# A change to a kernel

A Trainium2 kernel in Tile. Each change is traced through the code before it is run; then its result is given, and at the end why.

## The inputs

From the reference program:

~~~python
D_MODEL = 1024
BATCH = 1
SEQ = 256
DEPTH = 1
GRID_W = 64
CTX_LEN = 256
ATTN_WIDTH = 512
N_HEADS = 8
N_KV_HEADS = 2
HEAD_DIM = ATTN_WIDTH // N_HEADS
KV_REP = N_HEADS // N_KV_HEADS
KV_WIDTH = N_KV_HEADS * HEAD_DIM
CONV_WIDTH = D_MODEL - ATTN_WIDTH
CONV_HEADS = 8
CONV_K = 3
MIX_WIDTH = ATTN_WIDTH + CONV_WIDTH
IN_COLS = ATTN_WIDTH + 2 * KV_WIDTH + 3 * CONV_WIDTH
ROPE_THETA = 10000.0
ROPE_AXIS_DIM = HEAD_DIM // 2
ROPE_FREQS = ROPE_AXIS_DIM // 2
Q_BLOCK = 128
N_GROUPS = 4
EXPERTS_PER_GROUP = 8
N_EXPERTS = N_GROUPS * EXPERTS_PER_GROUP
TOP_K = 2
D_EXPERT = 768
MOE_BLOCK = 128
N_MOD = 6
EPS = 1e-6
N_META = 16
CHUNK = 128
PAD = CHUNK - N_META
RET_HEADS = 4
RET_DK = D_MODEL // RET_HEADS
RET_DV = 2 * RET_DK
SB_HEADS = D_MODEL // 64
SB_DH = 64
D_FF = -(-8 * D_MODEL // (3 * 256)) * 256
ROPE_BASE = 10000.0
NORM_EPS = 1e-6
GN_EPS = 1e-5
PROJ_WIDTH = sum(PROJ_SPLIT)
_drawn_inputs = setup_inputs
def setup_inputs(seed=0):
    out = dict(first_inputs(seed))
    for name, value in second_inputs(seed + 1).items():
        if name != "x":
            out[name + "_2"] = value
    return out
def setup_inputs(seed=0):
    import zlib
    import numpy as np
    out = dict(_drawn_inputs(seed))
    spreads = {}
    factors = {'norm1_g': 3.33,
     'q_norm_g': 8.0,
     'k_norm_g': 6.264,
     'attn_out_g': 4.248,
     'conv_out_g': 7.474,
     'norm2_g': 3.214,
     'norm_mix_post_2': 3.342,
     'norm_ffn_pre_2': 3.456,
     'norm_ffn_post_2': 4.617}
    for name, (base, spread) in spreads.items():
        noise = np.random.default_rng([zlib.crc32(name.encode()), seed]).standard_normal(out[name].shape)
        drawn = base * np.exp(spread * noise) if base else spread * noise
        out[name] = __import__('jax').numpy.asarray(drawn.astype(out[name].dtype))
    for name, factor in factors.items():
        out[name] = (out[name] * factor).astype(out[name].dtype)
    return out
~~~

## The kernel

This version passes the check below. Parts that the changes do not touch are left out, as marked.

~~~python
import math
from contextlib import ExitStack
import numpy as np
import concourse.bass as bass
import concourse.tile as tile
from concourse import mybir
from concourse._compat import with_exitstack
F32 = mybir.dt.float32
F32R = mybir.dt.float32r
BF = mybir.dt.bfloat16
AF = mybir.ActivationFunctionType
ALU = mybir.AluOpType
AX = mybir.AxisListType
PSUM = bass.MemoryType.PSUM
D = 1024
NE = 32
DE = 768
CAP = 32
EPS = 1e-6
GN_EPS = 1e-5
# ... lines 21 to 27 stand in the diff
    if at is None:
        sd, ss = sum(map(cost, dense)), sum(map(cost, steps))
        at, i, cd, cs = [], 0, cost(dense[0]), 0.0
        for st in steps:
            while i < len(dense) - 1 and cd / sd <= cs / ss:
                i += 1
                cd += cost(dense[i])
            at.append(i)
            cs += cost(st)
    j = 0
    while j < len(steps) and at[j] < 0:
        steps[j]()
        j += 1
    for i, d in enumerate(dense):
        d()
        while j < len(steps) and at[j] <= i:
            steps[j]()
            j += 1
    for st in steps[j:]:
        st()
def costs(c, f):
    f.cost = c
    return f
PK = {
# ... lines 52 to 58 stand in the diff
@with_exitstack
def block_pair_kernel(ctx: ExitStack, tc: tile.TileContext, A, out, dbg=None, stop=None):
    nc = tc.nc
    V, S, T, SP = nc.vector, nc.scalar, nc.tensor, nc.sync
# ... lines 63 to 66 left out
    const = ctx.enter_context(tc.tile_pool(name="const", bufs=1))
    mid_stack = ctx.enter_context(ExitStack())
    raw = ctx.enter_context(tc.tile_pool(name="raw", bufs=RB))
    hlp = [None, PIECE]
    PO = nc.gpsimd
    cnt = [0]
    def nm(s):
        cnt[0] += 1
        return f"{s}_{cnt[0]}"
    extra = {"pool": None, "n": 0}
    def load_raw(src, n=RN):
        pool = raw
        if extra["pool"]:
            pool = extra["pool"] if extra["n"] % (RB + RB2) >= RB else raw
            extra["n"] += 1
        t = pool.tile([128, RN], F32, tag="raw", name=nm("raw"))
        SP.dma_start(t[:, :n], src)
        return t[:, :n]
    def kview(ap, k):
        return ap.rearrange("p (k n) -> p k n", k=k)
    def split_w(ap, shape):
        n = int(np.prod(shape))
        h = hlp[0].tile([128, hlp[1]], F32R, tag="wh", name=nm("wh"))
        l = hlp[0].tile([128, hlp[1]], F32R, tag="wl", name=nm("wl"))
        hv, lv = h[:, :n], l[:, :n]
        if len(shape) == 2:
            hv, lv = kview(hv, shape[0]), kview(lv, shape[0])
        S.activation(hv, ap, AF.Copy)
        V.tensor_sub(lv, ap, hv)
        return hv, lv
# ... lines 97 to 101 left out
        for p, sh in PK[name]:
# ... lines 103 to 108 left out
    def rms_scale(pool, ss, m, n, P=128, eps=EPS):
# ... lines 110 to 112 left out
        t = pool.tile([P, m], F32, tag=f"rms_t{m}", name=nm("rt"), bufs=bf)
        V.tensor_scalar(v, ss, 1.0 / n, eps, op0=ALU.mult, op1=ALU.add)
        S.activation(t, v, AF.Ln)
        S.activation(r, t, AF.Exp, scale=-0.5)
        V.tensor_mul(t, r, r)
        V.tensor_mul(t, t, v)
        V.tensor_scalar(t, t, -0.5, 1.5, op0=ALU.mult, op1=ALU.add)
        V.tensor_mul(r, r, t)
        return r
# ... lines 122 to 129 stand in the diff
    gt2b = mid.tile([128, D], F32, tag="gt2b", name="gt2b")
    pkc = pk_load("pk_c", mid, PO)
    ss2 = mid.tile([128, 2], F32, tag="ss2", name="ss2")
    def t8(name):
        return mid.tile([128, 8, 256], F32, tag="T8", name=name, bufs=2)
    with ExitStack() as p1:
        big = p1.enter_context(tc.tile_pool(name="big", bufs=1, side="right"))
        sm = p1.enter_context(tc.tile_pool(name="sm", bufs=2, side="right"))
        hlp[:] = [p1.enter_context(tc.tile_pool(name="hl1", bufs=2, side="right")), PIECE]
        pq = p1.enter_context(tc.tile_pool(name="pq", bufs=8, space=PSUM))
        def bank(shape):
            t = pq.tile([128, 512], F32, tag="pq", name=nm("pq"))
            v = t[:shape[0], :int(np.prod(shape[1:]))]
            return kview(v, shape[1]) if len(shape) == 3 else v
        sc = sm.tile([128, 8, 2], F32, tag="sc", name="sc")
        S.activation(sc, cc, AF.Exp, scale=-1.0)
        V.tensor_scalar(sc, sc, 1.0, None, op0=ALU.add)
        V.reciprocal(sc, sc)
        cst = sm.tile([128, 8, 32], F32, tag="cst", name="cst", bufs=1)
        V.memset(cst, 0.0)
        V.tensor_mul(cst[:, :, 0:2], sc, cc)
        x_raw = {}
        def load_tok(src, name, keep):
            for t in range(2):
                xt = keep[:, t, :]
# ... lines 155 to 194 stand in the diff
                xnT[name] = t8("T" + name)
            dst, xt = xnT[name], x_raw[name, t]
            xn = sm.tile([128, D], F32, tag="xn", name=nm("xn"), bufs=1)
            ss = sm.tile([128, 1], F32, tag="ss", name=nm("ss"))
            S.activation(xn, xt, AF.Square, accum_out=ss)
            r = rms_scale(sm, ss, 1, D)
            V.tensor_scalar(xn, xt, r, None, op0=ALU.mult)
            xv = xn.rearrange("p (q j) -> p j q", j=8)
            for g in range(2):
                pt = bank([128, 4, 128])
                for j in range(4):
                    T.transpose(pt[:, j], xv[:, 4 * g + j], ident)
# ... lines 207 to 261 stand in the diff
                                         (hL["x"], wh, False, kk == 7)):
                        T.matmul(qk_ps[t], a[:, kk, tk], w[:, 0:512], start=st, stop=sp)
                        T.matmul(kv_ps[t], a[:, kk, tk], w[:, 512:768], start=st, stop=sp)
                    for a, w, st, sp in ((hH["c"], wh, kk == 0, False), (hH["c"], wl, False, False),
                                         (hL["c"], wh, False, kk == 7)):
                        T.matmul(kvc_ps[t], a[:, kk, tk], w[:, 512:768], start=st, stop=sp)
# ... lines 268 to 272 left out
        ssq = sm.tile([128, 24], F32, tag="ssq", name="ssq")
# ... lines 274 to 311 left out
        def k_T():
            pt = bank([128, 4, 128])
# ... lines 314 to 318 left out
        def q_T(t):
            def f():
                pt = bank([128, 4, 128])
                for b in range(4):
                    T.transpose(pt[:, b], qs[:, t, b * 128:(b + 1) * 128], ident)
                S.activation(qT[:, :, t * 128:(t + 1) * 128], pt, AF.Copy)
            return f
        cw, cog, aog, selh, selhT = (pkb[n] for n in ("conv_w", "conv_out_g", "attn_out_g", "selh", "selhT"))
        cv = big.tile([128, 4, 256], F32, tag="cv", name="cv")
# ... lines 328 to 331 left out
        def conv_unit(ch, w3):
            def f():
# ... lines 334 to 336 left out
                wh, wl = split_w(cvt["rv"][:, :, w3 * 128:(w3 + 1) * 128], (8, 128))
# ... lines 338 to 355 left out
        mHL = {}
        def head_sq(src, name):
            prs[name] = bank([8, 256])
            for b in range(4):
                sq = sm.tile([128, 256], F32, tag="cvq", name=nm("cvq"), bufs=1)
                S.activation(sq, src[:, b], AF.Square)
                T.matmul(prs[name], selh[:, b], sq, start=(b == 0), stop=(b == 3))
        def head_r(name):
            prs[name] = rms_scale(sm, prs[name], 256, 1, P=8)
        def head_norm(src, name, g, b0, b):
            if not mHL:
                mHL["H"] = big.tile([128, 8, 256], F32R, tag="Hc", name="mH")
                mHL["L"] = big.tile([128, 8, 256], F32R, tag="Lc", name="mL")
            mH, mL = mHL["H"], mHL["L"]
            pb = bank([128, 256])
            T.matmul(pb, selhT[:8, b], prs[name], start=True, stop=True)
            V.scalar_tensor_tensor(src[:, b], src[:, b], g[:, b:b + 1], pb, op0=ALU.mult, op1=ALU.mult)
            S.activation(mH[:, b0 + b], src[:, b], AF.Copy)
            V.tensor_sub(mL[:, b0 + b], src[:, b], mH[:, b0 + b])
        at = {}
        def sm_S(g, t, i):
            def f():
# ... lines 378 to 380 left out
                mx = sm.tile([128, 1], F32, tag="mx", name=nm("mx"), bufs=3)
# ... lines 382 to 391 left out
        def sm_T(g, t, i):
            def f():
                if i == 0:
                    at[g, t] = t8(nm("PT")).rearrange("p a n -> p (a n)").rearrange("p (b i q) -> p b i q", b=4, i=4)
                Pt = at[g, t, i]
                pt = bank([128, 4, 128])
                for b in range(4):
                    T.transpose(pt[:, b], Pt[:, b * 128:(b + 1) * 128], ident)
                if i % 2:
                    S.activation(at[g, t][:, :, i], pt, AF.Copy)
                else:
                    V.tensor_copy(at[g, t][:, :, i], pt)
            return f
        def sm_V(t):
            def f():
                if "aT" not in at:
                    at["aT"] = big.tile([128, 4, 256], F32, tag="qs", name="aT")
                po = bank([128, 4, 128])
                for b in range(4):
                    for g in range(2):
                        gp = slice(g * 64, (g + 1) * 64)
                        T.matmul(po[gp], vs[:, b, gp], at[g, t][:, b], start=(b == 0), stop=(b == 3),
                                 tile_position=(0, 64 * g))
                S.activation(at["aT"][:, :, t * 128:(t + 1) * 128], po, AF.Copy)
# ... lines 416 to 431 stand in the diff
        for n, hd in enumerate(heads + [None, None]):
            if hd:
                steps.append(sm_S(*hd))
            if n >= 2:
                hp = heads[n - 2]
                steps.append(sm_T(*hp))
                if hp[0] == 1 and hp[2] == 3:
# ... lines 439 to 471 stand in the diff
                V.tensor_mul(tm, pss[2 * t + n], gt1b[:, cs])
# ... lines 473 to 478 stand in the diff
    ps = moe_stack.enter_context(tc.tile_pool(name="ps", bufs=1, space=PSUM))
    def ps_(shape, n, bufs):
        t = ps.tile([128, n], F32, tag=f"ps{n}", name=nm("ps"), bufs=bufs)
        v = t[:shape[0], :int(np.prod(shape[1:]))]
        return kview(v, shape[1]) if len(shape) == 3 else v
    def ps1(shape):
        return ps_(shape, 512, 4)
    def ps2(shape):
        return ps_(shape, 1024, 2)
    W = mo.tile([128, 2, NE], F32, tag="W", name="W")
    W_over = mo.tile([128, 2, NE], F32, tag="W_over", name="W_over")
    cmax = mo.tile([128, 1], mybir.dt.int32, tag="cmax", name="cmax")
    rk2 = mo.tile([128, 2, NE], F32, tag="rk2", name="rk2")
    iom = pkc["iota_m"]
# ... lines 493 to 521 stand in the diff
            return ap[:, :, None].to_broadcast([128, 2, n])
# ... lines 523 to 530 stand in the diff
            V.tensor_tensor(oh, eq, bc(m2, n), op=ALU.is_equal)
            return oh
        gl = lg[:, :, 0:4]
        gm = small([2], "gm")
        ohg = first_max(gl, 4, "g", gm)
        ge = small([2, 4], "ge")
        V.tensor_sub(ge, gl, bc(gm, 4))
        S.activation(ge, ge, AF.Exp)
        gw = small([2], "gw")
        V.tensor_reduce(gw, ge, axis=AX.X, op=ALU.add)
# ... lines 541 to 555 left out
        V.tensor_scalar(w1, p2, 1.0, None, op0=ALU.add)
# ... lines 557 to 570 left out
        rp = ps1([128, 3, NE])
        T.matmul(rp[:, 0], tri, SELb[:, 0], start=True, stop=True)
        T.matmul(rp[:, 1], oneb, SELb[:, 0], start=True, stop=False)
        T.matmul(rp[:, 1], tri, SELb[:, 1], start=False, stop=True)
        T.matmul(rp[:, 2], oneb, SELb[:, 0], start=True, stop=False)
        T.matmul(rp[:, 2], oneb, SELb[:, 1], start=False, stop=True)
        rank = small([2, NE], "rank")
        V.tensor_copy(rank, rp[:, 0:2])
        cm = small([1], "cm")
        V.tensor_reduce(cm, rp[:, 2], axis=AX.X, op=ALU.max)
        V.tensor_copy(cmax, cm)
        V.scalar_tensor_tensor(W_over, rank, float(CAP), W, op0=ALU.is_ge, op1=ALU.mult)
        V.scalar_tensor_tensor(rk2, SEL, -4096.0, rank, op0=ALU.mult, op1=ALU.add)
    dump("W", W)
# ... lines 585 to 590 stand in the diff
        qs_ = slice(4 * q, 4 * q + 4)
        for t in range(2):
            V.tensor_tensor(P[:, t], iom[:, None, :].to_broadcast([128, 4, CAP]),
                            rk2[:, t, qs_, None].to_broadcast([128, 4, CAP]), op=ALU.is_equal)
            V.tensor_tensor(PW[:, t], P[:, t], W[:, t, qs_, None].to_broadcast([128, 4, CAP]), op=ALU.mult)
        px = ps2([128, 8, 128])
        for j in range(8):
# ... lines 598 to 604 stand in the diff
        for t in range(2):
            T.transpose(pw[:, t], PW[:, t].rearrange("p e s -> p (e s)"), ident)
        PWT = mw.tile([128, 2, 128], F32, tag="PWT", name=nm("PWT"), bufs=2)
        S.activation(PWT, pw, AF.Copy)
        return X, PWT
    last_silu = [None]
    def expert_in(X, el, sg, h):
        po = ps1([128, 384])
        for hf in range(2):
            gu = [kview(next_load(), 4) for _ in range(2)]
            for k in range(4):
                kk = 4 * hf + k
                for c in range(4):
                    T.matmul(po[32 * c:32 * c + 32], X[:, kk, el * 32:el * 32 + 32],
                             gu[c // 2][:, k, (c % 2) * 384:(c % 2) * 384 + 384], start=(kk == 0), stop=(kk == 7),
                             tile_position=(0, 32 * c))
# ... lines 621 to 623 left out
    def turn(h):
        hv = h.rearrange("p (q b) -> p b q", b=3)
        pt = ps1([128, 3, 128])
# ... lines 627 to 631 left out
    def expert_out(hT, e, Y):
        po = ps1([128, 256])
        for n in range(2):
            rv = kview(next_load(), 3)
            for b in range(3):
                for c in range(4):
                    T.matmul(po[32 * c:32 * c + 32], hT[:, b, (e % 2) * 64 + n * 32:(e % 2) * 64 + n * 32 + 32],
                             rv[:, b, c * 256:(c + 1) * 256], start=(n == 0 and b == 0), stop=(n == 1 and b == 2),
                             tile_position=(0, 32 * c))
        r0 = (e % 4) * 32
        for c in range(4):
            cs, p = slice(c * 256, (c + 1) * 256), slice(32 * c, 32 * c + 32)
            V.tensor_mul(Y[r0:r0 + 32, cs], po[p], gt2b[p, cs])
    def scatter(PWT, Y):
        for t in range(2):
# ... lines 647 to 649 left out
            V.tensor_add(x_sb[:, t], x_sb[:, t], po.rearrange("p n f -> p (n f)"))
    wg = A["w_gate"].rearrange("e (p j) f -> e p (j f)", j=8)
    wu = A["w_up"].rearrange("e (p j) f -> e p (j f)", j=8)
    wd = A["w_down"].rearrange("e (n p b) f -> e n p (b f)", n=2, b=3)
    chunks = []
    for e in range(NE):
        for hf in range(2):
            chunks += [w[e][:, hf * RN:(hf + 1) * RN] for w in (wg, wu)]
        if e >= 2:
            chunks += [wd[e - 2, n] for n in range(2)]
    chunks += [wd[e, n] for e in (NE - 2, NE - 1) for n in range(2)]
    ahead = []
# ... lines 662 to 675 stand in the diff
        with tc.For_i(0, NE, 1) as e:
            V.tensor_copy(wc[:, :, None], W_over[:, :, bass.ds(e, 1)])
            py = [ps2([128, 2, 512]) for _ in range(2)]
            for b in range(6):
                pg = []
                for w, wt in (("w_gate", wts[0]), ("w_up", wts[1])):
                    wv = kview(wt, 8)
                    SP.dma_start(wv, A[w][bass.ds(e, 1), :, b * 128:(b + 1) * 128]
                                 .rearrange("o (p j) f -> p (o j) f", j=8))
                    po = ps1([128, 256])
                    for k in range(8):
                        T.matmul(po, wv[:, k], xT[:, k], start=(k == 0), stop=(k == 7))
# ... lines 688 to 691 left out
                for t in range(2):
                    for n in range(2):
                        T.matmul(py[t][:, n], hb[:, t * 128:(t + 1) * 128], wts[0][:, n * 512:(n + 1) * 512],
                                 start=(b == 0), stop=(b == 5))
            for t in range(2):
                V.scalar_tensor_tensor(tm, py[t].rearrange("p n f -> p (n f)"), wc[:, t:t + 1], gt2b,
                                       op0=ALU.mult, op1=ALU.mult)
                V.tensor_add(x_sb[:, t], x_sb[:, t], tm)
# ... lines 700 to 702 left out
    def out_unit(e):
        q = e // 4
        expert_out(hTs[e // 2], e, Ys[:, q % 2])
# ... lines 706 to 712 stand in the diff
                    over_capacity()
    for e in range(NE):
        if e % 2 == 0:
            sg = mw.tile([128, 384], F32, tag="sg", name=nm("sg"), bufs=2)
            h = mw.tile([128, 384], F32, tag="h", name=nm("h"), bufs=2)
# ... lines 718 to 732 left out
    s2 = ctx.enter_context(tc.tile_pool(name="s2", bufs=1, reuse_waits="tile"))
    hlp[:] = [ctx.enter_context(tc.tile_pool(name="hl3", bufs=3, reuse_waits="tile")), PIECE]
    pp_pool = ctx.enter_context(tc.tile_pool(name="pp", bufs=8, space=PSUM, reuse_waits="tile"))
# ... lines 736 to 745 left out
    hT = s2.tile([128, 8, 272], F32R, tag="hH", name="h2H")
    hTl = s2.tile([128, 8, 272], F32R, tag="hL", name="h2L")
# ... lines 748 to 752 left out
    def s2_small(m, P=128):
        return s2.tile([128, m], F32, tag=f"s{m}", name=nm("s"), bufs=4)[:P]
    def to_T(xn, P, c0):
        for g in range(2):
            pt = pp([128, 4, P])
            for j in range(4):
                jj = 4 * g + j
# ... lines 760 to 773 left out
    for t in range(2):
# ... lines 775 to 782 left out
        r2 = rms_scale(s2, sa, 1, D)
        V.tensor_mul(r2, r2, r1)
        xn = s2.tile([128, D], F32, tag="junk", name=nm("xn"), bufs=2)
        V.scalar_tensor_tensor(xn, xt, r2, row_b, op0=ALU.mult, op1=ALU.mult)
        to_T(xn, 128, 16 + 128 * t)
        V.tensor_scalar(xt, xt, r1, None, op0=ALU.mult)
    dump("fb", x_sb)
    def proj_T(blk, x0, n, K=8, act=None, po=None):
        aH, aL = act if act else (hT, hTl)
        wh, wl = split_w(blk, (K, 128))
        po = pp([128, n]) if po is None else po
# ... lines 794 to 798 left out
    def proj_tok(blk, n, with_meta):
        po = [pp([128, n]) for _ in range(2)]
        pm = pp([64, n]) if with_meta else None
        def half(hf):
            for q in range(2):
                k0 = 4 * hf + 2 * q
                wh, wl = split_w(blk[:, k0:k0 + 2], (2, n))
                for k in range(2):
                    kk = k0 + k
                    f, l = kk == 0, kk == 7
                    for t in range(2):
                        tk = slice(16 + t * 128, 144 + t * 128)
# ... lines 811 to 813 left out
                    if with_meta:
                        ml = mst[:, kk].rearrange("p a b -> p (a b)")
                        T.matmul(pm, ml, wh[:, k], start=f, stop=False)
                        T.matmul(pm, ml, wl[:, k], start=False, stop=l)
        return po, pm, half
    def sigmoid(dst, src):
        S.activation(dst, src, AF.Exp, scale=-1.0)
        S.activation(dst, dst, AF.Ln, bias=1.0)
        S.activation(dst, dst, AF.Exp, scale=-1.0)
    yret = s2.tile([128, 8, 256], F32, tag="rows", name="yret")
    ysb = s2.tile([128, 8, 256], F32, tag="ysb", name="ysb")
    with ExitStack() as rs:
# ... lines 826 to 831 stand in the diff
            for i, (f0, f1, op) in enumerate(((c, s_, ALU.subtract), (s_, c, ALU.add))):
                t1 = rp.tile([128, 272], F32, tag="rt1", name=nm("rt1"))
                t2 = rp.tile([128, 272], F32, tag="rt2", name=nm("rt2"))
                V.tensor_mul(t1[:, :n], pa, f0)
                V.tensor_mul(t2[:, :n], pb, f1)
                V.tensor_tensor(o[:, i, :n], t1[:, :n], t2[:, :n], op=op)
        def ret_units(h):
            R = {}
            W = A["w_ret"][h]
# ... lines 841 to 863 left out
            def v(i, part):
                def f():
                    if part == 0:
                        R["v"] = proj_tok(tile_(1)[:, :, 128:384] if i == 0 else tile_(2), 256, True)
                    po, pm, half = R["v"]
                    half(part)
                    if part:
                        cs = slice(i * 256, (i + 1) * 256)
                        for t in range(2):
                            S.activation(R["vt"][:, t, cs], po[t], AF.Copy)
                        V.tensor_copy(R["vm"][:, cs], pm[32:64])
                        V.tensor_add(R["vm"][:, cs], R["vm"][:, cs], pm[0:32])
                return f
            def g(i, part):
                def f():
                    if part == 0:
                        R["g"] = proj_tok(tile_(3 + i), 256, False)
                    po, _, half = R["g"]
                    half(part)
                    if part:
                        for t in range(2):
                            d = R["sg"][:, t, i * 256:(i + 1) * 256]
                            sigmoid(d, po[t])
                            V.tensor_mul(d, d, po[t])
# ... lines 888 to 919 left out
                def f():
                    if t == 0:
                        R["yH"] = rp.tile([128, 4, 256], F32R, tag="yrH", name=nm("yrH"))
                        R["yL"] = rp.tile([128, 4, 256], F32R, tag="yrL", name=nm("yrL"))
                    pt = pp([128, 4, 128])
                    for b in range(4):
                        T.transpose(pt[:, b], R["y", t][:, b * 128:(b + 1) * 128], ident)
                    ts_ = slice(t * 128, (t + 1) * 128)
                    S.activation(R["yH"][:, :, ts_], pt, AF.Copy)
                    V.tensor_sub(R["yL"][:, :, ts_], pt, R["yH"][:, :, ts_])
                return f
            def ro(cb):
                def f():
                    if cb % 4 == 0:
                        R["ro"] = kview(load_raw(A["w_ret_out_2"][h, cb // 4], 2048), 4)
                    c0 = (cb % 4) * 128
                    po = proj_T(R["ro"][:, :, c0:c0 + 128], 0, 256, K=4, act=(R["yH"], R["yL"]))
                    if h == 0:
                        S.activation(yret[:, cb], po, AF.Copy)
                    else:
                        V.tensor_add(yret[:, cb], yret[:, cb], po)
# ... lines 941 to 960 left out
                def f():
                    if b == 0:
                        R["q"] = rp.tile([128, 2, 272], F32, tag="q", name=nm("sq"), bufs=2)
                    S.activation(R["q"][:, b, 0:256], proj_T(tile_(0)[:, :, b * 128:b * 128 + 128], 16, 256),
                                 AF.Copy, scale=0.125)
                return f
            def k(b):
                def f():
                    if b == 0:
                        R["k"] = rp.tile([128, 2, 272], F32, tag="k", name=nm("sk"), bufs=2)
                    blk = tile_(1)[:, :, 0:128] if b else tile_(0)[:, :, 256:384]
                    S.activation(R["k"][:, b], proj_T(blk, 0, 272), AF.Copy)
# ... lines 973 to 1031 left out
                def f():
                    if i == 0:
                        R["y"] = [pp([128, 256]) for _ in range(2)]
                    yp, e = R["y"][i // 2][hs(i)], R["e", i]
                    vc = slice(64 * i, 64 * i + 64)
                    T.matmul(yp, R["vt"][:, 0, vc], e[:, 0:256], start=True, stop=False)
                    T.matmul(yp[:, 128:256], R["vt"][:, 1, vc], e[:, 256:384], start=False, stop=False)
# ... lines 1039 to 1053 left out
                def f():
                    if cb == 0:
                        R["ro"] = kview(load_raw(A["w_sb_out_2"][g], 2048), 2)
                    po = proj_T(R["ro"][:, :, cb * 128:(cb + 1) * 128], 0, 256, K=2, act=(R["yH"], R["yL"]))
                    if g == 0:
                        S.activation(ysb[:, cb], po, AF.Copy)
                    else:
                        V.tensor_add(ysb[:, cb], ysb[:, cb], po)
# ... lines 1062 to 1067 left out
            def f():
                if i % 3 == 0:
                    n = min(3, 16 - i)
                    gt["t"] = kview(load_raw(A["w_gates"][:, i * 1024:(i + n) * 1024], n * 1024), 8)
                c0 = (i % 3) * 128
                po = proj_T(gt["t"][:, :, c0:c0 + 128], 16, 256)
                sg = s2.tile([128, D], F32, tag="junk", name=nm("gsg"), bufs=2)[:, 0:256]
                sigmoid(sg, po)
                y = (yret if i < 8 else ysb)[:, i % 8]
                V.tensor_mul(y, y, sg)
# ... lines 1078 to 1094 left out
    def tok_out(loads, K, aH, aL, x0):
        po = [[pp([128, 512]) for _ in range(2)] for _ in range(2)]
        kk = 0
        for src, kn in loads:
            rv = kview(load_raw(src, kn * 1024), kn)
            for k in range(kn):
                wh, wl = split_w(rv[:, k], (1024,))
                f, l = kk == 0, kk == K - 1
                for t in range(2):
                    tk = slice(x0 + t * 128, x0 + t * 128 + 128)
# ... lines 1105 to 1109 left out
    def add_normed(po, rg, t):
# ... lines 1111 to 1117 left out
        for n in range(2):
            cs = slice(n * 512, (n + 1) * 512)
# ... lines 1120 to 1131 left out
        po = tok_out([(A["w_out_2"][:, 0:3072], 3), (A["w_out_2"][:, 3072:6144], 3), (A["w_out_2"][:, 6144:8192], 2)],
                     8, mH, mL, 0)
# ... lines 1134 to 1142 left out
    with ExitStack() as rs:
# ... lines 1144 to 1163 left out
        po = tok_out(loads, NF, fH, fL, 0)
        for t in range(2):
            add_normed(po[t], row_a, t)
            for n in range(2):
                cs = slice(n * 512, (n + 1) * 512)
                SP.dma_start(out[t * 128:(t + 1) * 128, cs], x_sb[:, t, cs])
def pack(inputs):
    g = {k: np.asarray(v) for k, v in inputs.items()}
    f = np.float32
    P = {}
    P["x"] = g["x"].reshape(256, D)
    P["ctx"] = g["ctx"].reshape(256, D)
    P["cc"] = np.stack([g["c"].reshape(128, 8), g["c_ctx"].reshape(128, 8)], -1)
    wm = g["w_mod"].reshape(128, 8, 6, D)
    bm = g["b_mod"].reshape(6, D)
# ... lines 1179 to 1186 stand in the diff
    wq = wi[:, :, :512].reshape(128, 8, 8, 64)[:, :, hp].reshape(128, 8, 512)
    c0 = np.concatenate([wq, wi[:, :, 512:768]], 2)
    cvw = wi[:, :, 768:].reshape(128, 8, 3, 4, 128).transpose(3, 0, 1, 2, 4).reshape(4, 128, RN)
# ... lines 1190 to 1193 left out
    P["qkg"] = np.tile(np.stack([qg, qg[sw], kg, kg[sw]]), (128, 1, 1))
    P["conv_w"] = g["conv_w"].reshape(3, 4, 128).transpose(2, 1, 0)
    P["conv_out_g"] = g["conv_out_g"].reshape(4, 128).T
    P["attn_out_g"] = g["attn_out_g"].reshape(2, 4, 64).transpose(0, 2, 1).reshape(128, 4)
    wo = g["w_out"].reshape(2, 2, 4, 64, D)
# ... lines 1199 to 1205 stand in the diff
    for n in ("final_g", "norm_mix_post_2", "norm_ffn_post_2", "norm_mix_pre_2", "norm_ffn_pre_2"):
        P[n] = g[n].reshape(D)
    P["meta_tokens_2"] = g["meta_tokens_2"].reshape(16, D)
    def blocks(w):
        K, n = w.shape[1], w.shape[2] // 128
        return np.concatenate([w[:, :, i * 128:min(i + 3, n) * 128].reshape(128, -1) for i in range(0, n, 3)], 1)
    w2 = g["w_in_2"].reshape(8, 128, 11264).transpose(1, 0, 2)
    rq, rk, rv, rg, sq, sk, sv, ga, gb = np.split(w2, np.cumsum([1024, 1024, 2048, 2048, 1024, 1024, 1024, 1024]), axis=2)
    wr = []
# ... lines 1215 to 1239 left out
    lg = np.log1p(-(2.0 ** (-5.0 - np.arange(4, dtype=np.float64))))
# ... lines 1241 to 1255 left out
    P["rev8"] = np.tile(np.arange(8, 0, -1, dtype=f), (128, 1))
    P["iota_m"] = np.tile(np.arange(CAP, dtype=f) - f(4096), (128, 1))
# ... lines 1258 to 1272 left out
    sh = np.zeros((128, 4, 8), f)
# ... lines 1274 to 1278 left out
    for name, parts in PK.items():
        cols = []
        for p, sh in parts:
# ... lines 1282 to 1284 left out
        P[name] = np.concatenate(cols, 1)
# ... lines 1286 to 1302 left out
~~~

## The check

Each version is built for the chip and then run in the instruction-level simulator with its race detector on. The run must end, and the outputs must be finite and agree with the reference within bounds. A version can fail by a data race, a semaphore race, a deadlock, NaN or inf, wrong values, a read of memory that it has not written, or a refusal by the build. The simulator fills memory that was never written with NaN and refuses most reads of bytes that still belong to an earlier tile. Tile gives a tile its slot at its first write; tiles of one tag take their slots in the order in which the code first writes them, while other ready work may be reordered; a deadlock over slots is found when the kernel is built.

## Change 1, to the kernel above

~~~diff
--- before.py
+++ after.py
@@ -21,7 +21,7 @@
 PIECE = 1024
 RN = 3072
 RB = 6
-RB2 = 5
+RB2 = 6
 def weave(dense, steps, at=None):
     def cost(f):
         return getattr(f, "cost", 1.0)
@@ -52,7 +52,7 @@
     "pk_a": (("ident", (128,)), ("cc", (8, 2)), ("norm1_g", (8,)), ("bsel", (4, 32))),
     "pk_b": (("conv_w", (4, 3)), ("conv_out_g", (4,)), ("attn_out_g", (4,)), ("selh", (4, 8)), ("selhT", (4, 128)),
              ("cosF", (2, 64)), ("sinS", (2, 64)), ("qkg", (4, 64))),
-    "pk_c": (("w_rt", (8, 36)), ("rev8", (8,)), ("iota_m", (CAP,)), ("tri_lt", (128,))),
+    "pk_c": (("w_rt", (8, 64)), ("rev8", (8,)), ("iota_m", (CAP,)), ("tri_lt", (128,))),
     "pk_d": (("cosr", (272,)), ("sinr", (272,)), ("low_tri", (128,)), ("tri_lt", (128,)), ("low_tri_m", (128,)),
              ("ones_h", (4, 128))),
 }
@@ -122,8 +122,6 @@
     S.preload_act_table_set("natural_log_exp_and_others")
     pk = pk_load("pk_a", const, SP)
     ident, cc, n1g, bsel = pk["ident"], pk["cc"], pk["norm1_g"], pk["bsel"][:4]
-    one = const.tile([128, 128], F32, tag="one", name="one")
-    V.memset(one, 1.0)
     x_sb = const.tile([128, 2, D], F32, tag="x_sb", name="x_sb")
     mid = mid_stack.enter_context(tc.tile_pool(name="mid", bufs=1, side="right"))
     c_raw = mid.tile([128, 2, D], F32, tag="AS", name="c_raw")
@@ -155,40 +153,45 @@
                 SP.dma_start(xt, src[t * 128:(t + 1) * 128, :])
                 x_raw[name, t] = xt
         modp, bm = {}, {}
+        hcs = [slice(0, 512), slice(512, 1024)]
         def bias_load(G, eng):
-            bm[G] = sm.tile([4, 512], F32, tag="bmod", name=nm("bmod"), bufs=1)
+            bm[G] = sm.tile([4, 256], F32, tag="bmod", name=nm("bmod"))
             eng.dma_start(bm[G], A["b_mod"][:, G])
         bias_load(0, SP)
         load_tok(A["x"], "x", x_sb)
         pkb = pk_load("pk_b", sm, PO)
-        def mod_unit(G, k):
+        def mod_unit(G, u):
             def f():
-                if k == 0:
-                    modp[G] = bank([128, 512])
+                if u == 0:
+                    modp[G] = bank([128, 256])
                     if G:
                         bias_load(G, PO)
                 po = modp[G]
-                rt = load_raw(A["w_mod"][G, k], 2048)
-                for c in range(4):
-                    pc, tp = po[32 * c:32 * c + 32], (0, 32 * c)
-                    if k == 0:
-                        T.matmul(pc, bsel[:, c], bm[G], start=True, stop=False, tile_position=tp)
-                for c in range(4):
-                    pc, tp = po[32 * c:32 * c + 32], (0, 32 * c)
-                    T.matmul(pc, cst[:, k], rt[:, c * 512:(c + 1) * 512], start=False, stop=(k == 7),
-                             tile_position=tp)
-                if k == 7:
-                    mr = sm.tile([128, 512], F32, tag="mrow", name=nm("mrow"), bufs=1)
+                kn = min(3, 8 - 3 * u)
+                rt = kview(load_raw(A["w_mod"][G][:, u * RN:u * RN + kn * 1024], kn * 1024), 4 * kn)
+                if u == 0:
+                    for c in range(4):
+                        T.matmul(po[32 * c:32 * c + 32], bsel[:, c], bm[G], start=True, stop=False,
+                                 tile_position=(0, 32 * c))
+                for k in range(kn):
+                    for c in range(4):
+                        T.matmul(po[32 * c:32 * c + 32], cst[:, 3 * u + k], rt[:, 4 * k + c], start=False,
+                                 stop=(3 * u + k == 7), tile_position=(0, 32 * c))
+                if u == 2:
+                    mr = sm.tile([128, 256], F32, tag="mrow", name=nm("mrow"))
                     V.tensor_copy(mr, po)
                     modp[G] = mr
-            return costs(0.9, f)
-        def mod_row(G, c, use):
+            return costs(1.5, f)
+        def mod_row(G, use):
             def f():
-                pb = bank([128, 512])
-                p = 32 * c
-                T.matmul(pb, one[p:p + 1], modp[G][p:p + 1], start=True, stop=True, tile_position=(p, 0))
-                use(pb)
-            return costs(0.9, f)
+                for hf in range(2):
+                    pb = bank([128, 512])
+                    for c in range(2):
+                        p = 32 * (2 * hf + c)
+                        T.matmul(pb[:, c * 256:(c + 1) * 256], ident[:, p:p + 1].to_broadcast([128, 128]), modp[G],
+                                 start=True, stop=True)
+                    use(pb, hcs[hf])
+            return costs(1.8, f)
         xnT = {}
         def norm_T(name, t):
             if t == 0:
@@ -207,55 +210,63 @@
                 S.activation(dst[:, 4 * g:4 * g + 4, t * 128:(t + 1) * 128], pt, AF.Copy)
         norm_T("x", 0)
         norm_T("x", 1)
-        for k in range(8):
-            if k == 4:
-                load_tok(A["ctx"], "c", c_raw)
-            mod_unit(0, k)()
+        def mod_cols(hf):
+            pcol = bank([128, 2, 128])
+            for jj in range(2):
+                T.transpose(pcol[:, jj], modp[hf][:, jj * 128:(jj + 1) * 128], ident)
+            cl = sm.tile([128, 2, 4, 2], F32, tag="cols", name=nm("cols"))
+            pv = pcol.rearrange("p j (c m) -> p c j m", c=4)
+            for i in range(2):
+                for b in range(2):
+                    V.tensor_copy(cl[:, 0, 2 * b:2 * b + 2, i], pv[:, b, :, i])
+                    V.scalar_tensor_tensor(cl[:, 1, 2 * b:2 * b + 2, i], pv[:, 2 + b, :, i], 1.0,
+                                           n1g[:, 4 * hf + 2 * b:4 * hf + 2 * b + 2], op0=ALU.add, op1=ALU.mult)
+            return cl
+        load_tok(A["ctx"], "c", c_raw)
+        for u in range(3):
+            mod_unit(0, u)()
         rt_q, rt_k = [sm.tile([128, 2, 2, 64], F32, tag=f"rt_{n}", name=f"rt_{n}", bufs=1) for n in "qk"]
         for i, tb in enumerate((rt_q, rt_k)):
             for j, src in enumerate((pkb["cosF"], pkb["sinS"])):
                 V.tensor_mul(tb[:, j], src, pkb["qkg"][:, 2 * i + j, None, :].to_broadcast([128, 2, 64]))
         norm_T("c", 0)
         norm_T("c", 1)
-        pcol = bank([128, 4, 128])
-        for jj in range(4):
-            T.transpose(pcol[:, jj], modp[0][:, jj * 128:(jj + 1) * 128], ident)
-        cols = sm.tile([128, 4, 4, 2], F32, tag="cols", name="cols", bufs=1)
-        pcv = pcol.rearrange("p j (c m) -> p c j m", c=4)[:, :, :, 0:2]
-        V.tensor_copy(cols[:, 0:2], pcv[:, 0:2])
-        for i in range(2):
-            V.scalar_tensor_tensor(cols[:, 2:4, :, i], pcv[:, 2:4, :, i], 1.0,
-                                   n1g.rearrange("p (c j) -> p c j", c=2), op0=ALU.add, op1=ALU.mult)
-        cols = cols.rearrange("p c j m -> p (c j) m")
+        cols = {}
         AS = mid.tile([128, 2, D], F32, tag="AS", name="AS")
         A2b, sh2b = AS[:, 0], AS[:, 1]
         n2g = sm.tile([128, D], F32, tag="xn", name="n2g", bufs=1)
-        hcs = [slice(0, 512), slice(512, 1024)]
         def use_copy(dst):
-            return lambda pb: S.activation(dst(), pb, AF.Copy)
-        def use_scale(cs):
-            def f(pb):
-                V.scalar_tensor_tensor(A2b[:, cs], pb, 1.0, n2g[:, cs], op0=ALU.add, op1=ALU.mult)
-            return f
+            return lambda pb, cs: S.activation(dst()[:, cs], pb, AF.Copy)
+        def use_scale(pb, cs):
+            V.scalar_tensor_tensor(A2b[:, cs], pb, 1.0, n2g[:, cs], op0=ALU.add, op1=ALU.mult)
         hH, hL = {}, {}
         for name in ("x", "c"):
             hH[name] = big.tile([128, 8, 256], F32R, tag="H" + name, name="H" + name)
             hL[name] = big.tile([128, 8, 256], F32R, tag="L" + name, name="L" + name)
-        def modulate(k):
-            for i, name in enumerate(("x", "c")):
-                src = xnT[name][:, k]
-                S.activation(hH[name][:, k], src, AF.Identity, bias=cols[:, k, i:i + 1], scale=cols[:, 8 + k, i:i + 1])
-                V.tensor_scalar(src, src, cols[:, 8 + k, i:i + 1], cols[:, k, i:i + 1], op0=ALU.mult, op1=ALU.add)
-                V.tensor_sub(hL[name][:, k], src, hH[name][:, k])
+        def modulate(k, name):
+            i = ("x", "c").index(name)
+            src, cl = xnT[name][:, k], cols[k // 4]
+            sh, sc_ = cl[:, 0, k % 4, i:i + 1], cl[:, 1, k % 4, i:i + 1]
+            S.activation(hH[name][:, k], src, AF.Identity, bias=sh, scale=sc_)
+            V.tensor_scalar(src, src, sc_, sh, op0=ALU.mult, op1=ALU.add)
+            V.tensor_sub(hL[name][:, k], src, hH[name][:, k])
         qk_ps = [bank([128, 512]) for _ in range(2)]
         kv_ps = [bank([128, 256]) for _ in range(2)]
         kvc_ps = [bank([128, 256]) for _ in range(2)]
         for hf in range(2):
             rt = kview(load_raw(A["w_in"][0][:, hf * RN:(hf + 1) * RN]), 4)
+            if hf:
+                for u in range(3):
+                    mod_unit(1, u)()
+            ahead_w = [split_w(rt[:, k], (768,)) for k in range(1)]
+            cols[hf] = mod_cols(hf)
             for k in range(4):
                 kk = 4 * hf + k
-                modulate(kk)
-                wh, wl = split_w(rt[:, k], (768,))
+                modulate(kk, "x")
+                wh, wl = ahead_w.pop(0)
+                if k < 3:
+                    ahead_w.append(split_w(rt[:, k + 1], (768,)))
+                modulate(kk, "c")
                 for t in range(2):
                     tk = slice(t * 128, (t + 1) * 128)
                     for a, w, st, sp in ((hH["x"], wh, kk == 0, False), (hH["x"], wl, False, False),
@@ -416,16 +427,14 @@
             return f
         PO.dma_start(n2g, bcast_row(A["norm2_g"], D))
         gt1 = {}
-        def gt1_tile(i):
+        def gt1_tile():
             if not gt1:
                 gt1["t"] = big.tile([128, D], F32, tag="Lx", name="gt1b")
-            return gt1["t"][:, hcs[i]]
-        row_units = [mod_unit(1, k) for k in range(8)]
-        row_units += [mod_row(1, i, use_copy(lambda i=i: gt1_tile(i))) for i in range(2)]
-        row_units += [mod_row(1, 2 + i, use_copy(lambda i=i: sh2b[:, hcs[i]])) for i in range(2)]
-        row_units += [mod_unit(2, k) for k in range(8)]
-        row_units += [mod_row(2, i, use_scale(hcs[i])) for i in range(2)]
-        row_units += [mod_row(2, 2 + i, use_copy(lambda i=i: gt2b[:, hcs[i]])) for i in range(2)]
+            return gt1["t"]
+        row_units = []
+        for G, use in ((3, use_copy(lambda: sh2b)), (4, use_scale), (5, use_copy(lambda: gt2b))):
+            row_units += [mod_unit(G, u) for u in range(3)] + [mod_row(G, use)]
+        g1_units = [mod_unit(2, u) for u in range(3)] + [mod_row(2, use_copy(gt1_tile))]
         conv_units = [conv_unit(ch, w3) for ch in range(4) for w3 in range(3)]
         heads = [(g, t, i) for t in range(2) for g in range(2) for i in range(4)]
         steps = []
@@ -439,33 +448,22 @@
                     steps.append(sm_V(hp[1]))
         prep = [k_sq, q_sq, norms, k_rope, k_T, q_rope(0), q_T(0), q_rope(1), q_T(1)]
         dense = []
-        for c, m in zip([conv_units[i:i + 3] for i in range(0, 12, 3)], [row_units[i:i + 3] for i in range(0, 12, 3)]):
-            for x, y in zip(c, m):
-                dense += [x, y]
-        dense += [lambda: head_sq(cv, "c")] + row_units[12:14] + [lambda: head_r("c")] + row_units[14:16]
-        dense += [lambda b=b: head_norm(cv, "c", cog, 4, b) for b in range(4)] + row_units[16:]
+        for i, c in enumerate(conv_units):
+            dense += [c] + row_units[i:i + 1]
+        dense += [lambda: head_sq(cv, "c"), g1_units[0], lambda: head_r("c"), g1_units[1]]
+        dense += [lambda b=b: head_norm(cv, "c", cog, 4, b) for b in range(4)] + g1_units[2:]
         weave(dense, prep + steps)
         gt1b = gt1["t"]
         pss = [bank([128, 512]) for _ in range(4)]
         wo = {}
-        def w_out(kk):
-            def f():
-                if kk % 3 == 0:
-                    kn = min(3, 8 - kk)
-                    wo["t"] = kview(load_raw(A["w_out"][:, kk * 1024:(kk + kn) * 1024], kn * 1024), kn)
-                wh, wl = split_w(wo["t"][:, kk % 3], (1024,))
-                kb = (kk + 4) % 8
-                for t in range(2):
-                    tk = slice(t * 128, (t + 1) * 128)
-                    for a, w, st, sp in ((mHL["H"], wh, kk == 0, False), (mHL["H"], wl, False, False),
-                                         (mHL["L"], wh, False, kk == 7)):
-                        for n in range(2):
-                            T.matmul(pss[2 * t + n], a[:, kb, tk], w[:, n * 512:(n + 1) * 512], start=st, stop=sp)
-            return f
-        weave([w_out(kk) for kk in range(8)],
-              [lambda: head_sq(at["aT"], "a"), lambda: head_r("a")] +
-              [lambda b=b: head_norm(at["aT"], "a", aog, 0, b) for b in range(4)], [-1, 0, 1, 1, 2, 2])
-        for t in range(2):
+        def w_out_mm(kk, w_, t):
+            tk = slice(t * 128, (t + 1) * 128)
+            wh, wl = w_
+            for a, w, st, sp in ((mHL["H"], wh, kk == 0, False), (mHL["H"], wl, False, False),
+                                 (mHL["L"], wh, False, kk == 7)):
+                for n in range(2):
+                    T.matmul(pss[2 * t + n], a[:, (kk + 4) % 8, tk], w[:, n * 512:(n + 1) * 512], start=st, stop=sp)
+        def x_new(t):
             for n in range(2):
                 cs = hcs[n]
                 tm = sm.tile([128, 512], F32, tag="ropt", name=nm("tm"), bufs=1)
@@ -473,6 +471,25 @@
                 V.tensor_add(x_sb[:, t, cs], x_sb[:, t, cs], tm)
             sq = sm.tile([128, D], F32, tag="xn", name=nm("sq"), bufs=1)
             S.activation(sq, x_sb[:, t], AF.Square, accum_out=ss2[:, t:t + 1])
+        def w_out(kk):
+            def f():
+                if kk % 3 == 0:
+                    kn = min(3, 8 - kk)
+                    wo["t"] = kview(load_raw(A["w_out"][:, kk * 1024:(kk + kn) * 1024], kn * 1024), kn)
+                w = split_w(wo["t"][:, kk % 3], (1024,))
+                for t in range(2):
+                    if kk == 6:
+                        wo["w"] = w
+                    elif kk == 7:
+                        w_out_mm(6, wo["w"], t)
+                        w_out_mm(7, w, t)
+                        x_new(t)
+                    else:
+                        w_out_mm(kk, w, t)
+            return f
+        weave([w_out(kk) for kk in range(8)],
+              [lambda: head_sq(at["aT"], "a"), lambda: head_r("a")] +
+              [lambda b=b: head_norm(at["aT"], "a", aog, 0, b) for b in range(4)], [-1, 0, 1, 1, 2, 2])
         dump("xnew", x_sb)
     moe_stack = ctx.enter_context(ExitStack())
     mo = moe_stack.enter_context(tc.tile_pool(name="mo", bufs=1))
@@ -493,29 +510,33 @@
     hx2 = t8("hx2").rearrange("p a b -> p (a b)").rearrange("p (t d) -> p t d", t=2)
     with ExitStack() as rs:
         ro = rs.enter_context(tc.tile_pool(name="ro", bufs=1, side="right"))
-        r2 = rms_scale(ro, ss2, 2, D)
         wr, rev, trif = pkc["w_rt"], pkc["rev8"], pkc["tri_lt"]
         tri = ro.tile([128, 128], BF, tag="tri", name="tri")
         V.tensor_copy(tri, trif)
         oneb = ro.tile([128, 128], BF, tag="oneb", name="oneb")
         V.memset(oneb, 1.0)
         hx2T = ro.tile([128, 8, 256], F32, tag="hx2T", name="hx2T")
+        lgp = [ps1([64, 128]) for _ in range(2)]
+        lp = ps1([128, 2, 64])
+        lgT = ro.tile([64, 2, 128], F32, tag="lgT", name="lgT")
+        lg = ro.tile([128, 2, 36], F32, tag="lg", name="lg")
         for t in range(2):
-            V.scalar_tensor_tensor(hx2[:, t], x_sb[:, t], r2[:, t:t + 1], A2b, op0=ALU.mult, op1=ALU.mult)
+            r2 = rms_scale(ro, ss2[:, t:t + 1], 1, D)
+            V.scalar_tensor_tensor(hx2[:, t], x_sb[:, t], r2, A2b, op0=ALU.mult, op1=ALU.mult)
             V.tensor_add(hx2[:, t], hx2[:, t], sh2b)
             xv = hx2[:, t].rearrange("p (q j) -> p j q", j=8)
             pt = ps2([128, 8, 128])
             for j in range(8):
                 T.transpose(pt[:, j], xv[:, j], ident)
             for g in range(2):
-                S.activation(hx2T[:, 4 * g:4 * g + 4, t * 128:(t + 1) * 128], pt[:, 4 * g:4 * g + 4], AF.Copy)
+                (S.activation if g else V.tensor_copy)(hx2T[:, 4 * g:4 * g + 4, t * 128:(t + 1) * 128],
+                                                       pt[:, 4 * g:4 * g + 4], *([AF.Copy] if g else []))
+            for j in range(8):
+                T.matmul(lgp[t], wr[:, j], hx2T[:, j, t * 128:(t + 1) * 128], start=(j == 0), stop=(j == 7))
+            V.tensor_copy(lgT[:, t], lgp[t])
+            T.transpose(lp[:, t], lgT[:, t], ident[:64, :64])
+            V.tensor_copy(lg[:, t], lp[:, t, 0:36])
         dump("hx2", hx2)
-        lp = ps1([128, 2, 36])
-        for t in range(2):
-            for j in range(8):
-                T.matmul(lp[:, t], hx2T[:, j, t * 128:(t + 1) * 128], wr[:, j], start=(j == 0), stop=(j == 7))
-        lg = ro.tile([128, 2, 36], F32, tag="lg", name="lg")
-        V.tensor_copy(lg, lp)
         def small(shape, name, dt=F32):
             return ro.tile([128] + shape, dt, tag=name, name=name)
         def bc(ap, n):
@@ -523,8 +544,8 @@
         def first_max(vals, n, name, mx):
             V.tensor_reduce(mx, vals, axis=AX.X, op=ALU.max)
             eq = small([2, n], name + "q")
-            V.tensor_tensor(eq, vals, bc(mx, n), op=ALU.is_ge)
-            V.tensor_tensor(eq, eq, rev[:, None, 8 - n:].to_broadcast([128, 2, n]), op=ALU.mult)
+            for t in range(2):
+                V.scalar_tensor_tensor(eq[:, t], vals[:, t], mx[:, t:t + 1], rev[:, 8 - n:], op0=ALU.is_ge, op1=ALU.mult)
             m2 = small([2], name + "m")
             V.tensor_reduce(m2, eq, axis=AX.X, op=ALU.max)
             oh = small([2, n], name + "o")
@@ -585,6 +606,7 @@
     mw = moe_stack.enter_context(tc.tile_pool(name="mw", bufs=1, reuse_waits="tile"))
     extra["pool"] = moe_stack.enter_context(tc.tile_pool(name="raw2", bufs=RB2, reuse_waits="tile"))
     NQ = NE // 4
+    Xs = t8("Xs").rearrange("p a n -> p (a n)").rearrange("p (q a n) -> p q a n", q=2, a=8)
     def gather(q):
         P = mw.tile([128, 2, 4, CAP], F32, tag="P", name=nm("P"), bufs=2)
         PW = mw.tile([128, 2, 4, CAP], F32, tag="PW", name=nm("PW"))
@@ -598,7 +620,7 @@
             for t in range(2):
                 xv = hx2[:, t].rearrange("p (q j) -> p j q", j=8)
                 T.matmul(px[:, j], xv[:, j], P[:, t].rearrange("p e s -> p (e s)"), start=(t == 0), stop=(t == 1))
-        X = mw.tile([128, 8, 128], F32, tag="X", name=nm("X"), bufs=2)
+        X = Xs[:, q % 2]
         S.activation(X[:, 0:4], px[:, 0:4], AF.Copy)
         V.tensor_copy(X[:, 4:8], px[:, 4:8])
         pw = ps1([128, 2, 128])
@@ -662,14 +684,14 @@
     def next_load():
         return ahead.pop(0) if ahead else load_raw(chunks.pop(0))
     def over_capacity():
-        xT = t8("ovx")
+        xT = kview(raw.tile([128, RN], F32, tag="raw", name="ovx")[:, :2048], 8)
         for t in range(2):
             xv = hx2[:, t].rearrange("p (q j) -> p j q", j=8)
             pt = ps2([128, 8, 128])
             for j in range(8):
                 T.transpose(pt[:, j], xv[:, j], ident)
             V.tensor_copy(xT[:, :, t * 128:(t + 1) * 128], pt)
-        wts = [mw.tile([128, 1024], F32, tag=f"ow{i}", name=f"ow{i}") for i in range(2)]
+        wts = [raw.tile([128, RN], F32, tag="raw", name=f"ow{i}")[:, :1024] for i in range(2)]
         tm = wts[0]
         hb = mw.tile([128, 256], F32, tag="ovh", name="ovh")
         wc = mw.tile([128, 2], F32, tag="wc", name="wc")
@@ -706,7 +728,7 @@
         if e % 4 == 3:
             scatter(groups.pop(q)[1], Ys[:, q % 2])
             if q == NQ // 2 - 1:
-                for _ in range(min(RB + RB2, len(chunks))):
+                for _ in range(RB + RB2 - 3):
                     ahead.append(load_raw(chunks.pop(0)))
                 top = nc.values_load(cmax[0:1, 0:1], min_val=0, max_val=256)
                 with tc.If(top > CAP):
@@ -826,6 +848,8 @@
         rp = rs.enter_context(tc.tile_pool(name="rp", bufs=1, reuse_waits="tile"))
         pkd = pk_load("pk_d", rp, PO)
         cosr, sinr, lt, ut, ltm, onh = (pkd[n] for n in ("cosr", "sinr", "low_tri", "tri_lt", "low_tri_m", "ones_h"))
+        one = rp.tile([128, 128], F32, tag="one", name="one")
+        V.memset(one, 1.0)
         mask2 = ut[:, None, :].to_broadcast([128, 2, 128])
         def rot(pa, pb, c0, n, o):
             c, s_ = cosr[:, c0:c0 + n], sinr[:, c0:c0 + n]
@@ -1179,8 +1203,12 @@
     perm = (np.arange(128)[None, :] * 8 + np.arange(8)[:, None]).reshape(-1)
     wm = np.concatenate([wm[:, :, :2][..., perm], wm[:, :, 2:]], 2)
     bm = np.concatenate([bm[:2][:, perm], bm[2:]], 0)
-    P["w_mod"] = wm.reshape(128, 8, 3, 2048).transpose(2, 1, 0, 3)
-    P["b_mod"] = bm.reshape(3, 4, 512).transpose(1, 0, 2)
+    def halves(w):
+        w = w.reshape(w.shape[:-2] + (6, 4, 256))
+        first = [np.concatenate([w[..., 0, 2 * i:2 * i + 2, :], w[..., 1, 2 * i:2 * i + 2, :]], -2) for i in range(2)]
+        return np.stack(first + [w[..., i, :, :] for i in range(2, 6)], -3)
+    P["w_mod"] = halves(wm).transpose(2, 0, 1, 3, 4).reshape(6, 128, 8192)
+    P["b_mod"] = halves(bm).transpose(1, 0, 2)
     P["norm1_g"] = g["norm1_g"].reshape(128, 8)
     wi = g["w_in"].reshape(128, 8, 2304)
     hp = [0, 4, 1, 5, 2, 6, 3, 7]
@@ -1199,7 +1227,7 @@
     wo = np.stack([wo[1].reshape(4, 128, D), wo[0].transpose(1, 0, 2, 3).reshape(4, 128, D)])
     P["w_out"] = wo.reshape(8, 128, D).transpose(1, 0, 2).reshape(128, 8192)
     P["norm2_g"] = g["norm2_g"].reshape(D)
-    P["w_rt"] = np.concatenate([g["w_group"].reshape(128, 8, 4), g["w_router"].reshape(128, 8, 32)], 2)
+    P["w_rt"] = np.concatenate([g["w_group"].reshape(128, 8, 4), g["w_router"].reshape(128, 8, 32), np.zeros((128, 8, 28), f)], 2)
     P["w_gate"] = g["w_gate"].reshape(NE, D, DE)
     P["w_up"] = g["w_up"].reshape(NE, D, DE)
     P["w_down"] = g["w_down"].reshape(NE, DE, D)
~~~

### Trace

1. Hunks in diff order.
 - `RB2` 5 to 6: pool `raw2` and the modulus in `load_raw`.
 - `pk_c`: `w_rt` 36 to 64 columns per j.
 - `one` leaves `const`.
 - `mod_unit`/`mod_row`: six groups of 256 columns, three loads each, tags `bmod`, `mrow`, `raw`, `pq`; a broadcast `ident` column as stationary.
 - `mod_cols`: tag `cols`. `modulate` is split by name, with `ahead_w` over `wh`/`wl`.
 - Row units are regrouped; `gt1_tile` is whole.
 - `w_out` is reordered, and `x_new` is called per t.
 - Router: transposed logits `lgp`, `lp`, `lgT`; `first_max` is fused.
 - `Xs` in tag `T8` replaces the two `X` buffers.
 - `over_capacity`: `ovx`, `ow0`, `ow1` now in `raw`, tag `raw`. Prefetch becomes `RB + RB2 - 3`.
 - `one` reappears in `rp`.
 - `pack`: `halves`, zero-padded `w_rt`.

2. Packing of `w_mod`. `halves` gives per group 4 chunks of 256; groups 0 and 1 hold shift c=0,1 and scale c=2,3 of one half, and groups 2..5 are gt1, sh2, scale2, gt2. The result is 6 x 128 x 8 x 1024 = 6 x 128 x 8192. A load at u covers k = 3u.., kn = 3, 3, 2; at u=2 the slice is 6144:8192. `kview(..., 4*kn)` gives 256 columns per entry, and `rt[:, 4*k+c]` matches. The row uses G=3 for sh2b, 4 for scale, 5 for gt2b, 2 for gt1: consistent.

3. `mod_unit` PSUM. At u=0 four `bsel` matmuls start quadrants 0..3; each `start` clears only its own bank x quadrant, as the Trainium skill's PSUM page says. Later `cst` matmuls are 32 wide, so all 128 rows are written and `V.tensor_copy(mr, po)` reads nothing unwritten. `bsel` is [4, 4, 32] against `bm` [4, 256]: K is 4 on both sides.

4. `mod_row`: stationary [128, 128] with every column `e_p`, moving `modp[G]` [128, 256]; each output row is row p of `modp`. Two groups share bank `pb`, one finished before the other starts, so clearing bits costs no data. p = 32*(2*hf + c) gives rows 0, 32, 64, 96. A zero step in a later dimension of the operand leaves dim 0 at one row per partition. Closed.

5. `mod_cols(hf)`: two transposes of 128 columns; pcol index [p, j, c, m=32], so `pv[:, b, :]`-style access must be checked. `pcol.rearrange("p j (c m) -> p c j m")` makes `pv[:, b, :, i]` shape [128, 2], chunk b, j = 0,1, m = i. It fills entries 2b, 2b+1, that is j = 128-column pieces in order. Scale is `pv[:, 2+b]` with `n1g[:, 4*hf+2b:...]`. `cst[:, :, 0:2]` puts x and c in m = 0,1. Right.

6. Banks in phase 1: qk 2 + kv 2 + kvc 2 = 6 are held; at hf=1, `modp[1]` takes the seventh and pcol the eighth, out of `bufs=8`. Enough.
 `ahead_w`: at k the pieces k and k+1 exist, 2 of hl1's 2 slots; the split for k+2 waits for matmuls of k, issued earlier in code. At hf=1 the first split needs the slot of piece 2 of hf=0, also already used. In `w_out`, pieces 6 and 7 fill two slots and nothing further is split. No cycle.

7. `mrow` with two slots: `modp[1]` is last read by `mod_cols(1)`, before groups 3, 4, 5, 2, each read by its own `mod_row`. `n2g` (tag `xn`) is read by `use_scale` in the weave; `sq` in `x_new` follows. `gt1b = gt1["t"]` stands after the weave has run `mod_row(2)`. Fine.

8. Router: `lgp[t]` is 64 x 128, `wr[:, j]` 64 columns as stationary. `T.transpose(lp[:, t], lgT[:, t], ident[:64, :64])` gives 128 x 64, and 0:36 is copied. `ps512` has 4 slots against lgp 2 + lp 1, and `rp` takes the next. `eq` per t is `(vals >= mx) * rev`, the same value as before.

9. `Xs` in `T8` (2 slots): `hx2` holds one, `Xs` the other. `ovx` has left `T8`, which is necessary. Space: raw2 grows by 3072*4 = 12288 B; X frees 2*4096 and ow 2*4096 = 16384 B. Not a growth.

10. Do the three `raw` tiles of `over_capacity` find slots? `raw` has `RB` = 6. The prefetch makes 9 loads, and these are read only by later experts, after the `If`. The pool of each is chosen by `extra["n"] % (RB + RB2) >= RB`, now modulo 12.
 The count n at that point follows from `chunks`: 4 per expert, plus 2 for e-2 from e=2 on. The call sits in `out_unit` with q = 3, thus e=15, whose down chunks come after the in-chunks of expert 17. Popped by then: 18*4 + 16*2 = 104. `ahead` starts empty and the printed lines prefetch nowhere else; the loop body that calls `out_unit` is left out, but the order of `chunks` fixes the count of loads consumed. `extra["n"]` starts at 0 and counts only after `raw2` is set, which precedes all of these.

11. 104 mod 12 = 8. The nine loads have residues 8, 9, 10, 11 (raw2: 4) and 0, 1, 2, 3, 4 (raw: 5). So five of six `raw` slots hold prefetched weights and one is free, while two `raw2` slots sit idle. The 3 subtracted in `RB + RB2 - 3` counts both pools together, but the three new tiles all come from `raw`.

12. Following it: `V.tensor_copy(xT[...], pt)` gives `ovx` the sixth slot. `SP.dma_start(wv, ...)` into `wts[0]` needs another. Releases available: the five prefetched tiles wait for expert matmuls issued after the `If`; `ovx` waits for `T.matmul(po, wv[:, k], xT[:, k], ...)`, which needs that very weight. Code order of first writes puts the five loads before `ovx`, so reordering cannot exchange them, and an `If` is a discrete unit, so later experts cannot run inside it. `ow1` would need one more again. The wait is circular, whichever branch runs at run time.
 Before the change the overflow tiles lay in `T8` and `mw`, so taking all 11 slots did no harm.

13. The remaining places: `one` in `rp` is memset before the units that follow it there; whether a left-out phase 1 line used the old `one` cannot be told. `b_mod` is [4, 6, 256] after its transpose, matching `A["b_mod"][:, G]`.

14. Weighing: phase 1 and the router close. The slot demand of 5 + 3 against 6 holds on every schedule, and is found when the kernel is built. The forecast is a deadlock over tag `raw`; the residual doubt is a load count altered by the left-out expert loop.

Verdict before the run: it deadlocks (chance of passing: 8 in 100).

### Result

The version deadlocked.

~~~text
DeadlockException: Deadlock detected!
Tile PW_627_4413 (needed by I-4415, InstTensorTensor from kernel.py::617) is waiting for a slot of tag 'PW' of pool 'mw' (bufs=1); all of that tag's slots are held by PW_580_4055.
Tile ovx_3579 (needed by I-3578, BassTileConditionalBlock from kernel.py::734) is waiting for a slot of tag 'raw' of pool 'raw' (bufs=6); only 5 of that tag's slots are held (by raw_530_3554, raw_531_3556, raw_532_3558, raw_533_3560, raw_534_3562), but this control-flow block can't start until as many are free as its body uses.
Tile raw_567_3936 (needed by I-3937, InstDMACopy from kernel.py::83) is waiting for a slot of tag 'raw' of pool 'raw2' (bufs=6); all of that tag's slots are held by raw_526_3546, raw_527_3548, raw_528_3550, raw_529_3552, raw_560_3895, raw_561_3909.
If the tiles on a line above must be live at the same time, raise bufs= for their tag or give some of them another tag.
  line 1327, in kernel: with tile.TileContext(nc) as tc:
~~~

## Trying a fix

Steps 11 and 12 found it: the message's five held slots of tag 'raw', raw_530 to raw_534, are residues 0 to 4, and ovx_3579's conditional block needs three of six. The waits for PW_627 and raw_567 (pool 'raw2') stand behind that block.

~~~diff
--- before.py
+++ after.py
@@ -729,4 +729,5 @@
             scatter(groups.pop(q)[1], Ys[:, q % 2])
             if q == NQ // 2 - 1:
+                extra["n"] = RB
                 for _ in range(RB + RB2 - 3):
                     ahead.append(load_raw(chunks.pop(0)))
~~~

With the counter at 6, the nine prefetches have residues 6 to 11 and 0 to 2: six in raw2, three in raw, so three raw slots stay free for ovx, ow0 and ow1. Tile sizes do not change. Earlier loads are consumed before the block, so their slots come free. The remaining risks are a fault hidden behind the deadlock, such as a race or wrong values, and left-out lines that touch the counter; both look small. Chance of passing: 82 in 100.

The patched version passed the check.

The run confirms the count: with the prefetch split six to `raw2` and three to `raw`, the block starts and the outputs pass; the patched version was not run on a chip. The patch cures the fault and keeps all nine loads. The fifth and sixth of them now need the `raw2` slots of the two newest loads before them. That `PW_627` and `raw_567` "stand behind that block" is likely; it rests partly on left-out lines.

## Why change 1 failed

This conditional block starts only when tag `raw` has as many free slots as its body uses; the message itself states this rule. Free slots in `raw2` do not count towards `raw`. Before change 1, `t8("ovx")` and the `mw` tags `ow0` and `ow1` kept the overflow tiles out of `raw`, so the prefetch could fill it.

On a chip. The build stops while the instructions are being ordered, so no program exists and nothing reaches a chip.

The trace in hindsight. The forecast was right, and step 11 decided it. The message shows four of the nine loads in `raw2` and then five in `raw`, so it confirms the residue 8 that step 10's 104 loads give, although the expert loop is left out; the total itself it does not show. Step 12 is false where it says the copy "gives `ovx` the sixth slot" and that the load into `wts[0]` is what sticks: the conditional block itself, `I-3578`, never starts, and `ovx` is the tile reported as waiting. Its claim that the prefetched tiles are freed only by matmuls after the `If` fits the message. The two `raw2` slots that step 11 calls idle are so only when the nine loads have been placed: in the message `raw_560` and `raw_561` hold them, and neither is one of the nine. Step 13's doubt about a left-out use of `one` is answered by the patched version, which passes and leaves those lines as they are.

To carry over. When tiles first written inside a conditional block share a tag with tiles that are still live across the block, such as prefetched ones, count those live tiles per tag and pool, and check that the slots left free of that tag in that pool are as many as the body uses for the tiles first written inside it.
